# A change to a kernel

A Trainium2 kernel in raw Bass. Each change is traced through the code before it is run; then its result is given, and at the end why.

## The inputs

From the reference program:

~~~python
D_MODEL = 1024
BATCH = 1
SEQ = 512
DEPTH = 1
HEAD_DIM = 64
N_HEADS_A = 4
N_HEADS_C = 4
N_HEADS_D = 4
CONV_CH = 4 * HEAD_DIM
CONV_K = 3
MIX_WIDTH = (N_HEADS_A + N_HEADS_C + N_HEADS_D) * HEAD_DIM + CONV_CH
N_GROUPS = MIX_WIDTH // HEAD_DIM
BLOCK = 128
CMP_LEN = 32
CMP_STRIDE = 16
CMP_HIDDEN = 256
SEL_BLOCK = 64
N_SELECT = 16
NSA_WINDOW = 512
N_NSA_BRANCH = 3
DILATED_CONFIGS = ((128, 1), (512, 4), (2048, 16))
D_FF = -(-(8 * D_MODEL) // (3 * 256)) * 256
A_COLS = N_HEADS_A * HEAD_DIM + 6 * HEAD_DIM + N_NSA_BRANCH * N_HEADS_A
IN_COLS = A_COLS + 3 * CONV_CH + 3 * N_HEADS_C * HEAD_DIM + 3 * N_HEADS_D * HEAD_DIM
NEG_INF = -1e30
FORCE_SCORE = 1e6
RMS_EPS = 1e-6
DEPTH_2 = 4
N_MIXERS = 4
N_A = (DEPTH_2 + 3) // 4
N_B = (DEPTH_2 + 2) // 4
N_C = (DEPTH_2 + 1) // 4
N_D = DEPTH_2 // 4
A_HEADS = 4
A_DV = D_MODEL // A_HEADS
A_DK = A_DV // 2
A_CHUNK = 64
A_IN = 2 * A_HEADS * A_DK + 2 * A_HEADS * A_DV + 2 * A_HEADS
B_HEAD_DIM = 64
B_WINDOW = 128
def setup_inputs(seed=0):
    out = dict(first_inputs(seed))
    for name, value in second_inputs(seed + 1).items():
        if name != "x":
            out[name + "_2"] = value
    return out
def setup_inputs(seed=0):
    import zlib
    import numpy as np
    out = dict(_drawn_inputs(seed))
    spreads = {}
    factors = {'g_q_nsa': 8.0,
     'g_k_cmp': 8.0,
     'g_k_slc': 8.0,
     'g_k_win': 8.0,
     'pe_k_cmp': 6.171,
     'g_q_dil': 8.0,
     'g_k_dil': 6.82,
     'g_out': 3.294,
     'g_ffn': 4.542,
     'ada_b_2': 5.364,
     'mlstm_norm_2': 64.0,
     'swa_sinks_2': 8.0,
     'hgrn_lower_bounds_2': 5.836,
     'hgrn_norm_2': 8.0,
     'diff_norm_2': 31.824}
    for name, (base, spread) in spreads.items():
        noise = np.random.default_rng([zlib.crc32(name.encode()), seed]).standard_normal(out[name].shape)
        drawn = base * np.exp(spread * noise) if base else spread * noise
        out[name] = jnp.asarray(drawn.astype(out[name].dtype))
    for name, factor in factors.items():
        out[name] = (out[name] * factor).astype(out[name].dtype)
    return out
~~~

## The kernel

This version passes the check below. Parts that the changes do not touch are left out, as marked.

~~~python
from collections import namedtuple
from contextlib import ExitStack, contextmanager
import numpy as np
import concourse.bass as bass
import concourse.mybir as mybir
F32 = mybir.dt.float32
F32R = mybir.dt.float32r
I32 = mybir.dt.int32
ACT = mybir.ActivationFunctionType
ALU = mybir.AluOpType
AX_X = mybir.AxisListType.X
P = 128
S = 512
D = 1024
DT = D // P
HD = 64
FF = 2816
FT = FF // P
TT = S // P
SLOT = 8 * P
RING = 4
LEAD = 4
EARLY = 3
ADA_RING = 2
CMP_LEN, CMP_STRIDE = 32, 16
NCMP = (S - CMP_LEN) // CMP_STRIDE + 1
NSA_HEADS = 4
NEG = -1e30
BIG = 3e38
ALPHA = 8 ** 0.25
LAYERS = 4
PARTS = ["first", 0, 1, 2, 3]
LAM_INIT = [0.8 - 0.6 * float(np.exp(-0.3 * i)) for i in range(LAYERS)]
ROPE_THETA = 500000.0
SCALE = HD ** -0.5
SLOPES = [2.0 ** -(i + 1) for i in range(8)]
SLOPES_A, SLOPES_D = SLOPES[0::2], SLOPES[1::2]
W_IN_COLS = np.cumsum([0, 256, 64, 64, 64, 64, 64, 64, 12, 256, 256, 256, 256, 256, 256, 256, 256, 256])
(C_QA, C_KC, C_VC, C_KS, C_VS, C_KW, C_VW, C_GT, C_CB, C_CC, C_CU,
 C_QC, C_KCC, C_VCC, C_QD, C_KD, C_VD) = (int(v) for v in W_IN_COLS[:-1])
FIRST_TILES = ([C_QA, C_QA + P, C_CB, C_CB + P, C_QC, C_QC + P, C_QD, C_QD + P, C_KC, C_KS, C_KW,
                C_CC, C_CC + P, C_CU, C_CU + P, C_KCC, C_KCC + P, C_KD, C_KD + P])
FIRST_VALUES = [C_VCC, C_VCC + P, C_VD, C_VD + P]
MLSTM_TILES = [c for h in range(4) for c in (h * P, 512 + h * P)]
MLSTM_VALUES = [1024 + j * P for j in range(8)]
SWA_ORDER = [8, 0, 1, 2, 3, 4, 5, 6, 7]
SWA_TILES = [j * P for j in SWA_ORDER]
SWA_VALUES = [9 * P]
HGRN_TILES = [j * P for j in range(16)]
HGRN_VALUES = [2048 + j * P for j in range(8)]
DIFF_ORDER = [*range(8, 16), *range(8)]
DIFF_TILES = [j * P for j in DIFF_ORDER]
DIFF_VALUES = [2048 + j * P for j in range(8)]
VALUES_AND_BLOCKS = "bbvbbbvbbbvv"
TILE_ORDER = {1: SWA_ORDER, 3: DIFF_ORDER}
ROPE_PARTNER = [*range(8, 16), *range(8), *range(16, 32)]
IN_PROJ = {"first": (FIRST_TILES, FIRST_VALUES), 0: (MLSTM_TILES, MLSTM_VALUES), 1: (SWA_TILES, SWA_VALUES),
# ... lines 58 to 64 stand in the diff
    counted = {}
    for step in HG_STEPS:
        for hd, lv in step:
            if lv in levels:
                counted[hd, lv] = len(counted) + 1
    return counted
def hg_tiles(level):
    apart = max(HG_WIDTH[level], 32) if level > 5 else 0
# ... lines 73 to 81 stand in the diff
NORM_SUMS = {"first": 7, 0: 2, 3: 0}
NORM_COLS = {"in": 2 * TT, "first": 2 * TT, 0: TT, 2: TT, 3: TT}
NORM_EARLY = {"in": 4, "first": 7, 0: 3, 2: 6, 3: 6}
NORM_SPREAD = {"first": (2, 4), 0: (4, 5), 2: (4, 5), 3: (4, 5)}
COLS = {}
def _columns():
    at = 0
    for name, width in [("g_mix", 8), ("g_ffn", 8), ("g_out", 8), ("g_q_nsa", 1), ("g_k_slc", 1), ("g_k_win", 1),
                        ("g_k_cmp", 1), ("g_q_dil", 1), ("g_k_dil", 1), ("conv_w", 6), ("pe", 32), ("gate_w", 96),
                        ("b_gate", 12), ("w2", 256), ("ada_b", 192), ("ln_g", 64), ("ln_b", 64),
                        ("mlstm_gw", 64), ("mlstm_b", 2), ("mlstm_norm", 8), ("sinks", 16), ("lower", 32),
                        ("hgrn_norm", 8), ("diff_norm", 1), ("diff_lambda", 256)]:
        COLS[name] = (at, width)
        at += width
    return at
NCOLS = _columns()
KEPT = {"ident": 128, "ones": 128, "block64": 128, "eps6": 1, "tiny": 1, "eps6_32": 1, "eps5": 1}
LAYER_CONST = 1024
BIG_CONST = 3 * S
def constants():
    p, f = np.arange(P)[:, None], np.arange(P)[None, :]
    u = np.arange(S)[None, :]
    ident = (p == f).astype(np.float32)
    kept = np.concatenate([ident, np.ones((P, P)), (p // HD == f // HD) / HD, np.full((P, 1), 1e-6),
                           np.full((P, 1), 1e-19), np.full((P, 1), 32 * 32 * 1e-6), np.full((P, 1), 1e-5)], 1).astype(np.float32)
    dist = p + (S - P) - u
    causal = np.where(dist >= 0, 0.0, NEG)
    mult = (dist <= 128).astype(int) + (dist % 4 == 0) + (dist % 16 == 0)
    logmult = np.where((dist >= 0) & (mult > 0), np.log(np.maximum(mult, 1)) / SCALE, NEG)
    big = np.concatenate([dist, causal, logmult], 1).astype(np.float32)
    layer = np.zeros((5, P, LAYER_CONST), np.float32)
    t = np.arange(TT)[:, None] * P
    dc = (p[:, :, None] + t[None]) - (np.arange(NCMP) * CMP_STRIDE + CMP_LEN - 1)[None, None, :]
    dc = dc.reshape(P, TT * NCMP)
    layer[0, :, 0:124] = dc
    layer[0, :, 124:248] = dc >= 0
    layer[0, :, 248:372] = np.where(dc >= 0, 0.0, NEG)
    layer[0, :, 384:512] = p >= f
    layer[0, :, 512:640] = p < f
    layer[0, :, 640:768] = np.where(p < f, 0.0, NEG)
    layer[0, :, 768:896] = (p % 32 == 16 * (f // HD))
    layer[1, :, 768:896] = layer[4, :, 768:896] = layer[3, :, 896:] = (p % 32 == 0)
    for h in range(4):
        layer[1, h, h * P:(h + 1) * P] = 1.0
    layer[1, :, 512:640] = np.where(p <= f, 0.0, -NEG)
    inv = np.zeros((P, 1), np.float32)
    for b in (0, HD):
        for j in range(16):
            inv[b + j, 0] = np.float32(-1.0 if j < 8 else 1.0) * np.float32(ROPE_THETA) ** np.float32(-(j % 8) * 2.0 / 16)
    band = (P + p) - np.arange(2 * P)[None, :]
    for at in (2, 4):
        layer[at, :, 128:129] = inv
    layer[2, :, 256:512] = np.where((band >= 0) & (band < 128), 0.0, NEG)
    row, late = p % 32, f[:, 0:32]
    layer[3, :, 0:32] = row == late
    for lv in range(1, 6):
        b = 1 << (lv - 1)
        layer[3, :, lv * 32:(lv + 1) * 32] = (row // (2 * b) == late // (2 * b)) & (row % (2 * b) < b) & (late % (2 * b) >= b)
    layer[4, :, 256:768] = causal
    return kept, big, layer
PARTS_SPLIT = 3 * DT + FT
def mix_steps(part):
# ... lines 144 to 166 left out
def stream_length(parts):
    n = 0
    for part in parts:
        tiles, values = IN_PROJ[part]
        n += len(tiles) + len(values) + n_gates(part) + (8 if part == "first" else 0) + DT + 2 * FT + 3 * DT
    return n
def program(nc, xT, wstream, ada, cond, cols, kept, bigc, layerc, pos, yT, parts):
    slots_total = stream_length(parts)
    ctx = ExitStack()
    with ctx:
        base = 16512
        top = [0]
        def place(name, shape, dt, at=None):
# ... lines 180 to 197 left out
        kp = place("kept", [P, sum(KEPT.values())], F32)
# ... lines 199 to 220 left out
        for name, at, more in (("first", s1, h_at + 5 * S), ("late", big + 13312, big + 13312 + 3104)):
# ... lines 222 to 270 left out
        bank = [ctx.enter_context(nc.psum_tensor(f"bank{b}", [P, S], F32)) for b in range(8)]
# ... lines 272 to 316 left out
        names = ["const_loaded", "layer_const_loaded", "pos_loaded", "hi_done", "lo_done", "slot_used", "lin_free", "value_done",
# ... lines 318 to 322 left out
                 "gate_out", "blk_ready", "blk_hi_done", "blk_lo_done", "cmp_raw", "cmp_turned", "cmp_hidden", "cmp_act", "cmp_mm", "cmp_sq",
# ... lines 324 to 334 left out
        def job(q, k, width, bias_ap, values, sink=None, off=0, new_sink=False):
            return dict(q=q, k=k, w=width, bias=bias_ap, v=values, sink=sink, off=off, new_sink=new_sink)
# ... lines 337 to 438 left out
        def _(sp):
# ... lines 440 to 494 left out
            for at, part in enumerate(parts):
                tiles, values = IN_PROJ[part]
# ... lines 497 to 500 left out
                load_slots(len(tiles) + len(values) + n_gates(part))
# ... lines 502 to 513 left out
        def _(pool):
# ... lines 515 to 527 left out
            def hgrn():
                pool.wait_ge(sm.hg_ready, 1)
                for s, step in enumerate(HG_STEPS):
# ... lines 531 to 539 left out
                    if s in HG_LOW:
                        low(n["slot"])
                        n.add(slot=1)
            def input_low(tile, scaled, chunks=range(DT)):
                for c in chunks:
# ... lines 545 to 578 left out
            for at, part in enumerate(parts):
                tiles, values = IN_PROJ[part]
                inputs = len(tiles) + len(values) + n_gates(part) + (8 if part == "first" else 0)
# ... lines 582 to 613 left out
                if part == 2:
                    low_to(first_slot + len(tiles) + len(values) + LEAD)
# ... lines 616 to 624 left out
        def _(pe):
# ... lines 626 to 636 left out
            def m_tile(k, mt, i, step, mt_step, hi, lo, chunks, parts_from=None):
# ... lines 638 to 640 left out
                for s, m in enumerate(chunks):
                    if parts_from is not None:
                        pe.wait_ge(sm.part_lo, parts_from + c0 + m)
                    slot_products(k + s, i, step,
                                  [(bank[mt % 4][:, 0:hi.shape[2]], c, hi[:, c0 + c, :], lo[:, c0 + c, :])
                                   for c in range(m)], s == 0, s == len(chunks) - 1)
# ... lines 647 to 652 left out
            def linear(tiles, hi, lo, chunks, after_second=None):
                k, mt, per = n["slot"], n["mt"], len(chunks)
                done = 0
                if mt < 4:
                    for q in range(4):
                        m_tile(k + q * per, mt + q, 0, 0, 0, hi, lo, chunks)
# ... lines 659 to 662 left out
                if count:
                    with loop(pe, count) as i:
                        for q in range(4):
                            m_tile(k + (done + q) * per, mt + done + q, i, 4 * per, 4, hi, lo, chunks)
                for q in range(done + 4 * count, tiles):
                    m_tile(k + q * per, mt + q, 0, 0, 0, hi, lo, chunks)
# ... lines 669 to 732 left out
            def residual_tiles(done, hi, lo, chunks, sums, parts_from=None):
                k, mt, per = n["slot"], n["mt"], len(chunks)
                summed = 0
                for q in range(done, DT + 1):
                    if q < DT:
                        m_tile(k + (q - done) * per, mt + q - done, 0, 0, 0, hi, lo, chunks,
# ... lines 739 to 1019 left out
            def stick_breaking():
# ... lines 1021 to 1036 left out
                def values(hd):
                    e, b = hd % 2, HD * (hd % 2)
                    wait(pe, sm.st_out, hd - 1)
                    pe.wait_ge(sm.st_attn, hd + 1)
                    for j in range(TT):
                        op = mm(bank[6 + e][b:b + HD, j * P:S], first_v[:, j, hd * HD:(hd + 1) * HD],
                                st_z[e][:, SO[j]:SO[j] + CW[j]], start=j == 0, stop=j == TT - 1)
                    op.then_inc(sm.st_pv, 1)
# ... lines 1045 to 1052 left out
                values(0)
                scores(3)
                values(1)
                suffixes(2)
                suffixes(3)
                values(2)
                values(3)
# ... lines 1060 to 1067 left out
            def gate_piece(g, out, chunks):
                k = n["slot"] + g
                if chunks[0] == 0:
                    wait(pe, sm.gate_kept, n["gate"] + g)
                    pe.wait_ge(sm.lo_done, k + 1)
                r = k % RING
                for c in chunks:
                    mm(out, w_hi[r][:, c, :], h_hi[:, c, :], start=c == 0, stop=False)
                    mm(out, w_hi[r][:, c, :], h_lo[:, c, :], start=False, stop=False)
                    op = mm(out, w_lo[r][:, c, :], h_hi[:, c, :], start=False, stop=c == DT - 1)
                if chunks[-1] == DT - 1:
                    op.then_inc(sm.slot_used, 1)
# ... lines 1080 to 1083 left out
                        for at, row in ((0, 4), (16, 6)):
                            op = turn(bank[4][:, at + 4 * t:at + 4 * t + 4], ml_r[0:4, row, t * P:(t + 1) * P],
                                      ident[0:4, 0:4])
                    op.then_inc(sm.ml_turn, 1)
            score_at = [bank[1][:, 0:512], bank[3][:, 0:384], bank[4][:, 0:256], bank[3][:, 384:512]]
            def mlstm():
                items = out_norms(0)
                pe.wait_ge(sm.ml_w, 1)
                def scores(hd):
                    q, k = proj[:, 2 * hd, :], proj[:, 2 * hd + 1, :]
                    wait(pe, sm.ml_a, hd)
                    mm(bank[0][:, :], lc[0:4, hd * P:(hd + 1) * P], ml_r[0:4, 5, :], start=True, stop=True)
                    for j in range(TT):
                        op = mm(score_at[j], k[:, j * P:(j + 1) * P], q[:, j * P:S], start=True, stop=True)
                    op.then_inc(sm.ml_spread, 1)
                scores(0)
                for g in range(2):
                    gate_piece(g, bank[5][:, :], range(DT))
                for hd in range(4):
                    a = ml_a[hd % 2]
                    if hd < 3:
                        scores(hd + 1)
                    pe.wait_ge(sm.ml_a, hd + 1)
                    if hd == 3:
                        pe.wait_ge(sm.ml_ms, 1)
                    for t in range(TT):
                        for j in range(t + 1):
                            at = CO[j] + (t - j) * P
                            op = mm(ml_den[:, 4 * hd + t:4 * hd + t + 1], a[:, at:at + P], one, start=j == 0, stop=j == t)
                    op.then_inc(sm.ml_den, 1)
                    if hd == 3:
                        pe.wait_ge(sm.gate_kept, n["gate"] + 8)
                        for t in range(2):
                            out_spread(0, items, t)
                    wait(pe, sm.ml_out, 2 * hd)
                    for e in range(2):
                        for j in range(TT):
                            op = mm(bank[6 + e][:, j * P:S], ml_v[:, j, hd * 256 + e * P:hd * 256 + (e + 1) * P],
                                    a[:, CO[j]:CO[j] + CW[j]], start=j == 0, stop=j == TT - 1)
                        op.then_inc(sm.ml_num, 1)
                    if hd < 3:
                        gate_piece(2 * hd + 2, bank[5][:, :], range(DT))
                        if hd == 2:
                            pe.wait_ge(sm.ml_dd, 1)
                        group_sum(0, items, hd)
                        gate_piece(2 * hd + 3, bank[5][:, :], range(DT))
                n.add(slot=8, gate=8)
            def hgrn():
                def values(hd):
                    pe.wait_ge(sm.hg_unpacked, hd + 1)
                    pe.wait_ge(sm.hg_diag, HG_DIAG[hd, 7])
                    pe.wait_ge(sm.hg_wide, 2 * hd + 2)
                    wait(pe, sm.hg_out, hd - 1)
                    wait(pe, sm.g_kept, hd - 1)
                    for j in range(TT):
                        op = mm(bank[6 + hd % 2][:, j * P:S], hg_v[:, j, hd * P:(hd + 1) * P],
                                hg_p[hd % 2][:, j, 0:CW[j]], start=j == 0, stop=j == TT - 1)
                    op.then_inc(sm.hg_pv, 1)
                items = out_norms(2)
                pe.wait_ge(sm.hg_ready, 1)
                for s, step in enumerate(HG_STEPS):
                    if s - 1 in HG_SQUARE:
# ... lines 1146 to 1157 stand in the diff
                        if lv >= 2:
                            pe.wait_ge(sm.hg_early, HG_K[hd, lv])
                        if lv == 9:
                            wait(pe, sm.hg_wide, 2 * hd)
                            for j in range(2):
                                op = mm(bank[2][:, j * 256:(j + 1) * 256], kk[:, j * P:(j + 1) * P], qq[:, 256:S],
                                        start=True, stop=True)
                        elif lv == 8:
                            wait(pe, sm.hg_wide, 2 * hd - 1)
                            for j in (0, 2):
                                op = mm(bank[0][:, j * 64:j * 64 + P], kk[:, j * P:(j + 1) * P],
                                        qq[:, (j + 1) * P:(j + 2) * P], start=True, stop=True)
                        else:
                            m = HG_SLOT[hd, lv]
                            if m > 3:
                                user = HG_USER[m - 3]
                                if user in HG_PUT:
                                    pe.wait_ge(sm.hg_put, HG_PUT[user])
                                else:
                                    pe.wait_ge(sm.hg_diag, HG_DIAG[user])
                            for early, late, width in hg_tiles(lv):
                                row, at = early % P, late if lv > 5 else early // P * 32
                                op = mm(bank[3 + m % 3][row:row + width, at:at + width], kk[:, early:early + width],
                                        qq[:, late:late + width], start=True, stop=True)
                        op.then_inc(sm.hg_mm, 1)
                n.add(slot=8, gate=8)
                values(7)
                for t in range(2):
                    out_spread(2, items, t)
            def ffn(sums):
                early_tiles()
                linear(2 * FT - EARLY, h_hi, h_lo, [8])
                residual_tiles(0, hid_hi, hid_lo, [8, 8, 6], sums, parts_from=n["part"])
                n.add(part=FT)
            pe.wait_ge(sm.const_loaded, 48)
            for at, part in enumerate(parts):
                tiles, values = IN_PROJ[part]
                n.add(lc=2 if part == "first" else 1)
                if part == "first":
                    first_tile()
                    first_gates()
                    root_spread()
                    turn(bank[7][:, 0:P], rt[0][:, 0:P], ident).then_inc(sm.rms_turned, 1)
                    linear(len(tiles) - 1, h_hi, h_lo, [8], gate_turns)
                else:
                    early_tiles()
                    if part == 0:
                        mlstm_gates()
                    linear(len(tiles) - EARLY, h_hi, h_lo, [8])
                if part == "first":
                    first_values()
                else:
                    value_tiles(len(values), mlstm_rows if part == 0 else None)
                pe.wait_ge(sm.layer_const_loaded, 16 * n["lc"])
                pe.wait_ge(sm.lin_free, n["mt"])
                if part == "first":
                    first_mixer()
                elif part == 0:
                    mlstm()
                elif part == 1:
                    idle_products(6, 2)
                    pe.wait_ge(sm.mix_ready, n["mix"] + 1)
                    attention(swa_units(), AT["late"], side=(6,), dense=6)
# ... lines 1221 to 1237 left out
        def _(act):
# ... lines 1239 to 1407 left out
            def first_projections():
# ... lines 1409 to 1411 left out
                fn(gates, gates, ACT.Sigmoid).then_inc(sm.gate_out, 1)
# ... lines 1413 to 1472 left out
                    elif step == 14:
                        act.wait_ge(sm.att_out, 3 * TT)
                        group_squares("first", items, 6)
                    elif step == 17:
                        group_root("first", items, 0)
                attention(dil_units(), AT["first"], between)
            def rope_tables():
                n.add(rt=1)
                for f in range(2):
                    act.wait_ge(sm.rope_ang, 2 * n["rt"] - 1 + f)
                    fn(rope_cs[:, 1 - f, :], rope_cs[:, 1 - f, :], ACT.Sin).then_inc(sm.rope_ready, 1)
            def gate_evicted(g, at, out, function):
                act.wait_ge(sm.slot_used, n["slot"] + 1)
                fn(at, out, function).then_inc(sm.gate_kept, 1)
                split_ahead(1)
            def mlstm_gates():
                split_ahead(8)
                act.wait_ge(sm.ml_pre, 1)
                link(fn(ml_r[0:4, 2, :], ml_r[0:4, 1, :], ACT.Abs))
                link(fn(ml_r[0:4, 2, :], ml_r[0:4, 2, :], ACT.Exp, scale=-1.0))
                fn(ml_r[0:4, 2, :], ml_r[0:4, 2, :], ACT.Ln, bias=1.0).then_inc(sm.ml_log, 1)
                split_ahead(2)
                act.wait_ge(sm.ml_pre, 2)
                fn(ml_r[0:4, 6, :], ml_r[0:4, 2, :], ACT.Exp, scale=-1.0).then_inc(sm.ml_rows, 1)
                split_ahead(4)
                split_ahead(2)
            def mlstm():
                items = out_norms(0)
                act.wait_ge(sm.ml_w, 1)
                for hd in range(4):
                    act.wait_ge(sm.ml_diag, hd + 1)
                    for j in range(TT - 1):
                        fn(ml_e[:, CO[j] + P:CO[j] + CW[j]], bank[0][:, (j + 1) * P:S], ACT.Exp, scale=-1.0,
                           bias=ml_w[:, 4 * j + hd:4 * j + hd + 1])
                    for j in range(TT):
                        op = fn(ml_e[:, CO[j]:CO[j] + P], ml_d[:, j * P:(j + 1) * P], ACT.Exp, scale=-1.0,
                                bias=ml_w[:, 4 * j + hd:4 * j + hd + 1])
                    op.then_inc(sm.ml_exp, 1)
                    if hd:
                        act.wait_ge(sm.ml_out, 2 * hd)
                        group_squares(0, items, hd - 1)
                    gate_evicted(2 * hd, proj[:, 8 + 2 * hd, :], bank[5][:, :], ACT.Sigmoid)
                    gate_evicted(2 * hd + 1, proj[:, 9 + 2 * hd, :], bank[5][:, :], ACT.Sigmoid)
                n.add(gate=8)
                group_root(0, items, 0)
            def hgrn_gates():
                mt = n["mt"]
                split_ahead(8)
                act.wait_ge(sm.hg_lb, 1)
                fn(lb_w[:, 0:32], lb_w[:, 0:32], ACT.Exp).then_inc(sm.hg_lbe, 1)
                split_ahead(6)
                for h0 in (0, 4):
                    for hd in range(h0, h0 + 4):
                        act.wait_ge(sm.lin_free, mt + 9 + hd)
                        fn(hg_k[:, hd, :], proj[:, 8 + hd, :], ACT.Sigmoid, scale=-1.0)
                        fn(proj[:, 8 + hd, :], proj[:, 8 + hd, :], ACT.Sigmoid).then_inc(sm.hg_sig, 1)
                    split_ahead(2)
                split_ahead(6)
            def hgrn():
                def gate_out(g):
                    act.wait_ge(sm.hg_late, HG_Q[g, 2])
                    act.wait_ge(sm.hg_early, HG_K[g, 2])
# ... lines 1535 to 1542 stand in the diff
                            act.wait_ge(sm.hg_late, HG_Q[hd + 1, 3])
                            act.wait_ge(sm.hg_early, HG_K[hd + 1, 3])
                        act.wait_ge(sm.hg_out, hd + 1)
                        group_squares(2, items, hd)
                    for hd, lv in step:
                        weights = hg_p[hd % 2]
                        if lv in (6, 7):
                            level = bank[3 + HG_SLOT[hd, lv] % 3][:, :].rearrange("p (t q) -> p t q", t=TT)
                            act.wait_ge(sm.hg_mm, HG_MM[hd, lv])
                            if lv == 6:
                                wait(act, sm.hg_pv, hd - 1)
                                fn(weights[0:32, :, 32:64], level[0:32, :, 32:64], ACT.Copy)
                                fn(weights[64:96, :, 96:128], level[64:96, :, 96:128], ACT.Copy).then_inc(sm.hg_diag, 1)
                                act.wait_ge(sm.hg_put, HG_PUT[hd, 5])
                                for row in range(0, P, 32):
                                    op = fn(weights[row:row + 32, :, row:row + 32], hg_w[hd % 2][row:row + 32, :, :], ACT.Copy)
                                op.then_inc(sm.hg_unpacked, 1)
                            else:
                                fn(weights[0:64, :, 64:128], level[0:64, :, 64:128], ACT.Copy).then_inc(sm.hg_diag, 1)
                        elif lv == 8:
                            act.wait_ge(sm.hg_mm, HG_MM[hd, lv])
                            fn(weights[:, 0, 128:256], bank[0][:, 0:128], ACT.Copy)
                            fn(weights[:, 2, 128:256], bank[0][:, 128:256], ACT.Copy).then_inc(sm.hg_wide, 1)
                        elif lv == 9:
# ... lines 1567 to 1573 stand in the diff
                k, mt, m0, p0 = n["slot"], n["mt"], n["m"], n["part"]
                def up(q, i):
                    wait(act, sm.part_lo, p0 + q - 1 + 4 * i)
                    act.wait_ge(sm.slot_used, k + 2 * q + 1 + 8 * i)
                    fn(sil[q % 2], bank[(mt + 2 * q) % 4][:, :], ACT.Silu).then_inc(sm.sil_done, 1)
                    split(k + 2 * q + LEAD, i, 8)
                    split(k + 2 * q + 1 + LEAD, i, 8)
                    act.wait_ge(sm.lin_free, mt + 2 * q + 2 + 8 * i)
                    act.wait_ge(sm.const_loaded, 48)
                    fn(hid_hi[:, q + 4 * i, :], sil[q % 2], ACT.Copy).then_inc(sm.part_hi, 1)
                with act.Fori(0, 5) as i:
                    for q in range(4):
                        up(q, i)
                for q in range(20, 22):
                    up(q, 0)
                n.add(slot=2 * FT, mt=2 * FT, part=FT)
            sil = [lc[:, r * S:(r + 1) * S] for r in range(2)]
            act.wait_ge(sm.const_loaded, 48)
            def first_input():
                def square(c):
                    wait(act, sm.n_sum, c - 1)
                    fn(sq[c % 2][:, :], x[:, c, :], ACT.Square).then_inc(sm.n_sq, 1)
                def scaled_high(c):
                    fn(h_hi[:, c, :], x[:, c, :], ACT.Identity, scale=col("g_mix", c)).then_inc(sm.part_hi, 1)
                for squares, slot, highs in (((0, 1), None, (0, 1)), ((2, 3), 0, (2,)), ((4,), None, (3,)), ((), 1, (4,)),
                                             ((5,), None, (5, 6, 7)), ((), 2, ()), ((6, 7), 3, ())):
                    for c in squares:
                        square(c)
                    if slot == 3:
                        fn(act_spare, ones[:, 0:1], ACT.Sqrt)
                    if slot is not None:
                        split(slot)
                    for c in highs:
                        scaled_high(c)
                n.add(sq=DT, part=DT)
                act.wait_ge(sm.n_sum, DT)
                fn(rt[0][:, 0:P], bank[6][:, 0:P], ACT.Sqrt, bias=eps6_32, scale=32 * 32 / D).then_inc(sm.n_root, 1)
            for at, part in enumerate(parts):
                tiles, values = IN_PROJ[part]
                n.add(lc=2 if part == "first" else 1)
                if part == "first":
                    first_input()
                if part == "first":
                    cond_silu()
                if part == "first":
                    first_projections()
                elif part == 0:
                    mlstm_gates()
                elif part == 2:
                    hgrn_gates()
                elif part == 3:
                    split_ahead(12)
                    act.wait_ge(sm.lam_in, 1)
                    fn(lam_w[:, 2:4], lam_w[:, 0:2], ACT.Exp).then_inc(sm.lam_exp, 1)
                    split_ahead(len(tiles) + len(values) - 12)
                else:
                    split_ahead(len(tiles) + len(values))
                n.add(mt=len(tiles) + len(values))
                if part in ("first", 1):
                    fn(act_spare, ones[:, 0:1], ACT.Exp)
                act.wait_ge(sm.lin_free, n["mt"])
                act.wait_ge(sm.layer_const_loaded, 16 * n["lc"])
                if part == "first":
# ... lines 1637 to 1683 left out
        def _(dve):
# ... lines 1685 to 1766 left out
            def keep(tiles, values, between=lambda t: None, order=None, row=None):
# ... lines 1768 to 1775 left out
                if len(values) == 1:
                    v.tensor_copy(swa_v.rearrange("p t g d -> p (t g d)"), tile_done(1)[:, :]).then_inc(sm.lin_free, 1)
                else:
                    for t, out in enumerate(values):
# ... lines 1780 to 1995 left out
            def first_values():
# ... lines 1997 to 2014 left out
                dve.wait_ge(sm.gate_out, 1)
# ... lines 2016 to 2043 left out
            def stick_breaking():
# ... lines 2045 to 2060 left out
                def output(hd):
                    dve.wait_ge(sm.st_pv, hd + 1)
                    b = HD * (hd % 2)
                    v.tensor_copy(half(4 + hd // 2, hd), bank[6 + hd % 2][b:b + HD, :]).then_inc(sm.st_out, 1)
# ... lines 2065 to 2070 left out
                output(0)
                scaled(2)
                keep(2)
                output(1)
# ... lines 2075 to 2078 left out
                output(2)
                output(3)
# ... lines 2081 to 2142 left out
            def mlstm():
# ... lines 2144 to 2156 left out
                def output(hd):
                    for e in range(2):
                        dve.wait_ge(sm.ml_num, 2 * hd + e + 1)
                        v.tensor_copy(proj[:, 2 * hd + e, :], bank[6 + e][:, :]).then_inc(sm.ml_out, 1)
# ... lines 2161 to 2176 left out
                def before(t):
                    if t == 1:
                        sizes(1)
                        output(3)
# ... lines 2181 to 2185 left out
                for hd in range(3):
                    diagonal(hd + 1)
                    output(hd)
# ... lines 2189 to 2201 left out
                                    col("lower", 0, 32).rearrange("p (l c) -> p l c", l=4),
                                    top.unsqueeze(1).to_broadcast([P, 4, 8]), ALU.subtract).then_inc(sm.hg_lb, 1)
                elif t == 12:
                    dve.wait_ge(sm.hg_lbe, 1)
                    link(v.tensor_reduce(top, e.rearrange("p (l c) -> p c l", l=4), AX_X, ALU.add))
                    v.tensor_tensor(lb, e[:, 8:16], e[:, 16:24], ALU.add)
                    v.tensor_tensor(one_lb, e[:, 0:8], e[:, 24:32], ALU.add)
                    link(v.reciprocal(top, top))
                    v.tensor_tensor(lb, lb, top, ALU.mult)
                    link(v.tensor_tensor(one_lb, one_lb, top, ALU.mult))
                elif t == 15:
                    for hd in range(8):
                        f = proj[:, 8 + hd, :]
                        dve.wait_ge(sm.hg_sig, hd + 1)
                        v.tensor_scalar(hg_k[:, hd, :], hg_k[:, hd, :], one_lb[:, hd:hd + 1], None, ALU.mult)
                        op = v.tensor_scalar(f, f, one_lb[:, hd:hd + 1], lb[:, hd:hd + 1], ALU.mult, ALU.add)
                    link(op)
                    for b in (2, 4, 8, 16):
                        pairs = hg_pow[b // 2].rearrange("p (n h) -> p n h", h=2)
                        link(v.tensor_tensor(hg_pow[b], pairs[:, :, 0], pairs[:, :, 1], ALU.mult))
                elif t == 19:
                    for weights in hg_p:
                        for j in range(TT):
                            v.memset(weights[:, j, 0:P], 0.0)
                    for packed in hg_w:
                        v.memset(packed[:, :, :], 0.0)
                    for b in (32, 64, 128):
                        pairs = hg_pow[b // 2].rearrange("p (n h) -> p n h", h=2)
                        op = v.tensor_tensor(hg_pow[b], pairs[:, :, 0], pairs[:, :, 1], ALU.mult)
                        if b < 128:
                            link(op)
                    op.then_inc(sm.hg_ready, 1)
                    dve.wait_ge(sm.hg_ready, 1)
            def hgrn():
                def late_update(hd, lv):
                    if lv == 0:
                        return
                    wait(dve, sm.hg_mm, HG_MM[hd, lv - 1])
                    if lv == 1:
                        late, factor = proj[:, hd, :], proj[:, 8 + hd, :]
                    else:
                        b = HG_WIDTH[lv - 1]
                        late, factor = halves(proj[:, hd, :], b)[1], hg_factor(hd, b, 0)
                        if lv == 9:
                            late, factor = late[:, 1:2, :], factor[:, 1:2, :]
                    v.tensor_tensor(late, late, factor, ALU.mult).then_inc(sm.hg_late, 1)
                def put(hd, lv):
                    if lv >= 6:
                        return
                    dve.wait_ge(sm.hg_mm, HG_MM[hd, lv])
                    wait(dve, sm.hg_put, HG_PUT[hd, lv] - 1)
                    if lv == 0:
                        wait(dve, sm.hg_unpacked, hd - 1)
                    mask = lc[:, lv * 32:(lv + 1) * 32]
                    v.copy_predicated(hg_w[hd % 2][:, :, :],
                                      mask.bitcast(I32).unsqueeze(1).to_broadcast([P, TT, 32]),
                                      bank[3 + HG_SLOT[hd, lv] % 3][:, 0:P].rearrange("p (t q) -> p t q", t=TT)
                                      ).then_inc(sm.hg_put, 1)
                def keep_sum(hd):
                    dve.wait_ge(sm.g_sum, n["gsum"] + hd + 1)
                    v.tensor_copy(norm_columns(2, hd, hd + 1), norm_sums(2, hd, hd + 1)).then_inc(sm.g_kept, 1)
                def output(hd):
# ... lines 2264 to 2276 stand in the diff
                keep_sum(6)
                group_inverse(2, items, 0)
                output(7)
                n.add(slot=8)
                group_norm(items, 0, NORM_SPREAD[2])
                group_norms(2, items, lambda t: keep_sum(7) if t == 3 else None)
            def lambdas():
                a = col("diff_lambda", 0, 256).rearrange("p (l d) -> p l d", l=4)
                prod = small[:, 0:128].rearrange("p (l d) -> p l d", l=2)
                link(v.tensor_tensor(prod, a[:, 0:4:2, :], a[:, 1:4:2, :], ALU.mult))
                v.tensor_reduce(lam_w[:, 0:2], prod, AX_X, ALU.add).then_inc(sm.lam_in, 1)
                v.tensor_scalar(lam_w[:, 5:6], col("diff_norm"), 1.0 - LAM_INIT[3], None, ALU.mult)
            def lambda_out():
                dve.wait_ge(sm.lam_exp, 1)
                link(v.tensor_tensor(lam, lam_w[:, 3:4], lam_w[:, 2:3], ALU.subtract))
                link(v.tensor_scalar(lam, lam, -LAM_INIT[3], None, ALU.add))
            def ffn(ahead, layer):
                k, mt, p0, s0, a0, cg = n["slot"], n["mt"], n["part"], n["sil"], n["ada"], n["cg"]
                def ada_slot(a, kc, i):
                    dve.wait_ge(ada_loaded[a % ADA_RING], 16 * (a // ADA_RING + 1) + 64 * i)
                    w = ada_raw[a % ADA_RING][:, :]
                    v.tensor_tensor_reduce(w, w, cond_row[:, :], 1.0, 0.0, ALU.mult, ALU.add,
                                           ada_part[:, kc:kc + 1]).then_inc(sm.ada_used, 1)
                def ada_out(g, i):
                    dve.wait_ge(sm.ada_used, a0 + 8 * g + 8 + 8 * i)
                    v.tensor_tensor(mod[ahead % 2][:, bass.ds(8 * g + 8 * i, 8)], ada_part[:, :],
                                    co[:, bass.ds(COLS["ada_b"][0] + 48 * ahead + 8 * g + 8 * i, 8)],
                                    ALU.add).then_inc(sm.ada_mod, 1)
                    dve.wait_ge(sm.ada_mod, cg + g + 1 + i)
                def up(q, i):
                    dve.wait_ge(sm.sil_done, s0 + q + 1 + 4 * i)
                    dve.wait_ge(sm.slot_used, k + 2 * q + 2 + 8 * i)
                    v.tensor_tensor(sil[q % 2], bank[(mt + 2 * q + 1) % 4][:, :], sil[q % 2],
                                    ALU.mult).then_inc(sm.lin_free, 2)
                    dve.wait_ge(sm.part_hi, p0 + q + 1 + 4 * i)
                    v.tensor_tensor(hid_lo[:, q + 4 * i, :], sil[q % 2], hid_hi[:, q + 4 * i, :].bitcast(F32),
                                    ALU.subtract).then_inc(sm.part_lo, 1)
                if ahead is not None:
                    n.add(cond=1)
                    dve.wait_ge(sm.cond_done, n["cond"])
                with dve.Fori(0, 5) as i:
                    for q in range(4):
                        if ahead is not None:
                            ada_slot(a0 + 2 * q, 2 * q, i)
                            ada_slot(a0 + 2 * q + 1, 2 * q + 1, i)
                        up(q, i)
                    if ahead is not None:
                        ada_out(0, i)
                for q in range(20, 22):
                    if ahead is not None:
                        for kc in range(4 * (q - 20), 4 * (q - 20) + 4):
                            ada_slot(a0 + 40 + kc, kc, 0)
                    up(q, 0)
                if ahead is not None:
                    ada_out(5, 0)
                    n.add(ada=48, cg=6)
                    dve.wait_ge(sm.ada_mod, n["cg"])
                    more = mod[ahead % 2][:, :].rearrange("p (s k) -> p s k", s=2)[:, :, 8:24]
                    link(v.tensor_scalar(more, more, 1.0, None, ALU.add))
                n.add(slot=2 * FT, mt=2 * FT, part=FT, sil=FT)
            sil = [lc[:, r * S:(r + 1) * S] for r in range(2)]
            dve.wait_ge(sm.const_loaded, 48)
# ... lines 2339 to 2346 left out
            for at, part in enumerate(parts):
                tiles, values = IN_PROJ[part]
# ... lines 2349 to 2409 left out
def weight_stream(a, parts):
    out = []
    every = [j * P for j in range(DT)]
    for part in parts:
# ... lines 2414 to 2420 left out
        tiles, values = IN_PROJ[part]
        out += slot_rows(w_in, tiles)
        kinds = {"v": slot_rows(w_in, values) if len(values) < TT else []}
        if len(values) >= TT:
            for g in range(0, len(values), TT):
                w = np.concatenate([w_in[:, c:c + P] for c in values[g:g + TT]], 1)
# ... lines 2427 to 2491 left out
~~~

## The check

Each version is built for the chip and then run in the instruction-level simulator with its race detector on. The run must end, and the outputs must be finite and agree with the reference within bounds. A version can fail by a data race, a semaphore race, a deadlock, NaN or inf, wrong values, a read of memory that it has not written, or a refusal by the build. The simulator fills memory that was never written with NaN and refuses most reads of bytes that still belong to an earlier tile.

## Change 1, to the kernel above

~~~diff
--- before.py
+++ after.py
@@ -58,7 +58,7 @@
            2: (HGRN_TILES, HGRN_VALUES), 3: (DIFF_TILES, DIFF_VALUES)}
 GATE_TILES = {0: [2048 + j * P for j in range(8)], 2: [3072 + j * P for j in range(8)]}
 HG_WIDTH = [0, 1, 2, 4, 8, 16, 32, 64, 128, 256]
-HG_APART = 5
+HG_APART = 4
 HG_STEPS = [[(hd, s - HG_APART * hd) for hd in range(8) if 0 <= s - HG_APART * hd < len(HG_WIDTH)]
             for s in range(HG_APART * 7 + len(HG_WIDTH))]
 def hg_count(levels):
@@ -73,9 +73,10 @@
     width = apart or 32
     return [(at, at + apart, width) for at in range(0, S, 2 * width if apart else width)]
 HG_GATE_AT = [HG_APART * (g + g // 4) + 1 for g in range(8)]
-HG_GATE = {HG_GATE_AT[g] + q: (g, (2 * q, 2 * q + 1)) for g in range(8) for q in range(4)}
-HG_LOW = [HG_GATE_AT[g] + 6 for g in range(7)]
-HG_SQUARE = {HG_APART * (hd + 2) + 3: hd for hd in range(7)}
+HG_GATE = {HG_GATE_AT[g] + q: (g, tuple(range(3 * q, min(3 * q + 3, DT)))) for g in range(8) for q in range(3)}
+HG_LOW = [HG_GATE_AT[g] + 5 for g in range(7)]
+HG_VALUES = {HG_APART * hd + 11: hd for hd in range(7)}
+HG_SQUARE = {s + 1: hd for s, hd in HG_VALUES.items()}
 HG_MM, HG_Q, HG_K, HG_SLOT = (hg_count(levels) for levels in (range(10), range(1, 10), range(2, 10), range(8)))
 HG_PUT, HG_DIAG = hg_count(range(6)), hg_count((6, 7))
 HG_USER = {m: which for which, m in HG_SLOT.items()}
@@ -1146,12 +1147,15 @@
                         group_sum(2, items, HG_SQUARE[s - 1])
                     g, chunks = HG_GATE.get(s, (0, ()))
                     if chunks:
-                        gate_piece(g, bank[1][:, :], chunks[0:1])
-                    if s % HG_APART == 0 and s >= 2 * HG_APART:
-                        values(s // HG_APART - 2)
+                        gate_piece(g, bank[1][:, :], chunks[0:1] if len(step) > 1 else chunks)
+                    if s in HG_VALUES:
+                        values(HG_VALUES[s])
                     for place_of, (hd, lv) in enumerate(step):
-                        if chunks and place_of == len(step) - 1:
-                            gate_piece(g, bank[1][:, :], chunks[1:2])
+                        if place_of:
+                            rest = chunks[1:] if place_of == len(step) - 1 else chunks[1:2]
+                            chunks = chunks[:1] + chunks[1 + len(rest):]
+                            if rest:
+                                gate_piece(g, bank[1][:, :], rest)
                         kk, qq = hg_k[:, hd, :], proj[:, hd, :]
                         if lv >= 1:
                             pe.wait_ge(sm.hg_late, HG_Q[hd, lv])
@@ -1535,8 +1539,8 @@
                     gate_evicted(g, hg_gate_at[g], bank[1][:, :], ACT.Silu)
                 items = out_norms(2)
                 for s, step in enumerate(HG_STEPS):
-                    if s - 4 in HG_GATE_AT:
-                        gate_out(HG_GATE_AT.index(s - 4))
+                    if s - 3 in HG_GATE_AT:
+                        gate_out(HG_GATE_AT.index(s - 3))
                     if s in HG_SQUARE:
                         hd = HG_SQUARE[s]
                         if hd in (0, 2):
@@ -1567,7 +1571,6 @@
                             act.wait_ge(sm.hg_mm, HG_MM[hd, lv])
                             fn(weights[:, 0, 256:512], bank[2][:, 0:256], ACT.Copy)
                             fn(weights[:, 1, 128:384], bank[2][:, 256:512], ACT.Copy).then_inc(sm.hg_wide, 1)
-                gate_out(7)
                 n.add(gate=8)
                 group_root(2, items, 0)
             def ffn():
@@ -2264,13 +2267,13 @@
                     dve.wait_ge(sm.hg_pv, hd + 1)
                     v.tensor_copy(proj[:, hd, :], bank[6 + hd % 2][:, :]).then_inc(sm.hg_out, 1)
                 for s, step in enumerate(HG_STEPS):
-                    for at in range(2):
+                    for at in range(3):
                         if at < len(step):
                             late_update(*step[at])
                         if s and at < len(HG_STEPS[s - 1]):
                             put(*HG_STEPS[s - 1][at])
-                    if s % HG_APART == 1 and s > 2 * HG_APART:
-                        output(s // HG_APART - 2)
+                    if s - 1 in HG_VALUES:
+                        output(HG_VALUES[s - 1])
                     if s - 2 in HG_SQUARE:
                         keep_sum(HG_SQUARE[s - 2])
                 items = out_norms(2)
~~~

### Trace

1. Hunks in diff order.
 - `HG_APART = 4`: reshapes `HG_STEPS` and counts made from it (`HG_MM`, `HG_Q`, `HG_K`, `HG_SLOT`, `HG_PUT`).
 - `HG_GATE`, `HG_LOW`, `HG_VALUES`, `HG_SQUARE`: positions of gate pieces (bank 1), Pool splits, value products (banks 6, 7) and squares.
 - PE: gate chunks are dealt out between level products, and `values` moves.
 - ACT: `gate_out` at `s - 3`, and the tail `gate_out(7)` removed (`slot_used`, `gate_kept`).
 - DVE: up to three entries per step, and `output` moves (`hg_late`, `hg_put`, `hg_out`).

2. Step table. There are 4*7+10 = 38 steps, 0 to 37. Step 0 is [(0,0)]. Step 4 is [(0,4),(1,0)]. Step 8 is [(0,8),(1,4),(2,0)], step 9 [(0,9),(1,5),(2,1)], step 10 [(1,6),(2,2)], step 37 [(7,9)]. At most three entries occur, and `for at in range(3)` covers them. In a three-entry step the first is level 8 or 9, so a middle step still takes only two of the slots in banks 3 to 5.

3. Are all scheduled actions inside 0 to 37? `HG_GATE_AT` = 1, 5, 9, 13, 21, 25, 29, 33; gate pieces end at 35. `HG_LOW` = 6, 10, 14, 18, 26, 30, 34, still seven entries. `HG_VALUES` = 11, 15, ..., 35 for heads 0 to 6. `HG_SQUARE` = 12, ..., 36. `group_sum` runs at 13, ..., 37. `output` runs at 12, ..., 36. `keep_sum` runs at 14, ..., 34 for heads 0 to 5; head 6 would be step 38, and the standing `keep_sum(6)` after the loop takes it. `gate_out` runs at 4, 8, 12, 16, 24, 28, 32, 36; the eighth is inside the loop, so the removed tail call is replaced once. Nothing is lost or doubled.

4. Does each gate receive chunks 0 to 7 once, in order? For s=1 the step has one entry, so all of (0,1,2) goes at once. For s=5, two entries: (0,), then at `place_of` 1 it is last and `rest` is (1,2). For s=9, three entries: (0,), then `rest` = (1,) and `chunks` becomes (0,2), then `rest` = (2,). For s=35, (6,) then (7,). Chunks (6,7) under three entries would leave an empty `rest`, guarded by `if rest`. For empty `chunks`, slicing gives () throughout. `start=c == 0`, `stop=c == DT - 1` and the single `slot_used` increment on a call ending in 7 all hold, and the `gate_kept` wait comes only with chunk 0.

5. Can another matmul disturb the open group in bank 1? The Trainium skill's PSUM page says `first_mm` clears bits over its own bank and quadrants. Level products go to banks 0, 2 and 3 to 5, and values to 6 and 7. Where `norm_sums` lies is left out; its group already interleaved with open gates. The next gate waits `gate_kept`, n+g: gate 1 starts at 5 and gate 0 is evicted at ACT step 4. Nothing printed disturbs it.

6. Slot banks. `m > 3` waits on the user of m-3. In the middle, step 9: (1,5) waits on the second slot of step 7, (1,3), put in DVE step 8; (2,1) waits on (1,4), put in DVE step 9 at `at`=1, before `late_update(2,1)`. Step 10: (2,2) waits on (1,5), put at `at`=1 of step 10. Step 8: (2,0) waits on `HG_DIAG[0,7]`, from ACT step 7. Every producer needs PE only up to the previous step, so there is no cycle here.

7. Do counters rise in the order the tables count? DVE issues `late_update(*step[at])` with `at` ascending, matching `HG_Q`, and `put` over the previous step ascending, matching `HG_PUT`. In step 10, prev = [(0,9),(1,5),(2,1)]: nothing, put(1,5), put(2,1). ACT reaches (hd,6) at 4hd+6 and (hd,7) next, matching `HG_DIAG`. `hg_wide` rises at 4hd+8 and 4hd+9, and the next head's at 4hd+12, so 2hd+1 and 2hd+2 remain exact.

8. Three heads now overlap, while `hg_p` and `hg_w` have two copies. Head 2 writes `hg_w[0]` first in `put(2,0)`, behind `hg_unpacked` 1, from ACT step 6. `hg_p[0]` is next written at (2,6), ACT step 14, behind `wait(act, sm.hg_pv, hd - 1)` = 1, which is `values(0)` at PE step 11. Head 2 at levels 0 and 1 does not write `hg_p`. Bank 0 at level 8 waits `hg_wide` 2hd-1 and bank 2 at level 9 waits 2hd, the reads by the preceding head. Each reuse has its own wait.

9. Banks 6 and 7. `values(2)` at step 19 waits `hg_out` 1 (`output(0)`, DVE 12) and `g_kept` 1 (`keep_sum(0)`, DVE 14). `keep_sum(0)` needs `group_sum` at PE 13, which needs squares at ACT 12, which need `output(0)`, which needs `values(0)` at PE 11. Its own needs are `hg_wide` 2 from ACT step 9, `hg_diag` 2 from ACT step 7 and `hg_unpacked` 1 from ACT step 6. The chain only goes forward. At the end `values(7)` needs `hg_out` 6 (DVE 32), `g_kept` 6 (DVE 34) and `hg_wide` 16 (ACT 37), none behind it.

10. `output(hd)` overwrites `proj[:, hd, :]`. Could level 9 still be reading it as `qq`? That product is PE step 4hd+9, `values` is 4hd+11, and the Trainium skill's TensorE page states that matmuls complete in program order, so `hg_pv` covers it.

11. Gate eviction one step earlier: `gate_out(0)` at ACT 4 waits `slot_used`, raised at PE 3, and `HG_Q[0,2]`, `HG_K[0,2]` from step 2; `gate_out(7)` at 36 waits for head 7 level 2, step 30. The unprinted target buffer keeps those explicit waits. Pool's split at 6 follows the `split_ahead(1)` at ACT 4. Gate 7's low half comes from Pool step 18, long before PE 33. Square waits `HG_Q[hd + 1, 3]` (steps 7 and 15) precede ACT 12 and 20. Pool's own step loop is left out; whether it takes three entries is not visible.

12. Weighing. Counts, bank reuse and loop ends all agree. The riskiest new access is a third head writing `hg_w[0]` while head 0 is unfinished, closed by `wait(dve, sm.hg_unpacked, hd - 1)`. What remains is the unprinted Pool loop and norm buffers. The forecast is that the check is met.

Verdict before the run: it passes the check (chance of passing: 86 in 100).

### Result

The version passed the check. It also gave the right result on a Trainium2 chip.

## Why change 1 passed

A near version deadlocked:

~~~text
DeadlockException: Deadlock detected!
simulate(): machine quiescent with 19 timeline(s) still parked — deadlock:
  core 0 I-16727: parked on SemWait { wait: SyncWait { sync_type: semaphore, id: 105, ant_name: Some("slot_used"), wait_mode: sem_ge_imm, wait_value: Some(318), wait_reg: None }, receive_overhead_ns: 8 }
  core 0 I-20713: parked on SemWait { wait: SyncWait { sync_type: semaphore, id: 213, ant_name: Some("hg_mm"), wait_mode: sem_ge_imm, wait_value: Some(7), wait_reg: None }, receive_overhead_ns: 7 }
[cut]
~~~

From that version to this one:

~~~diff
--- before.py
+++ after.py
@@ -1148,5 +1148,5 @@
                     g, chunks = HG_GATE.get(s, (0, ()))
                     if chunks:
-                        gate_piece(g, bank[1][:, :], chunks[0:1])
+                        gate_piece(g, bank[1][:, :], chunks[0:1] if len(step) > 1 else chunks)
                     if s in HG_VALUES:
                         values(HG_VALUES[s])
@@ -1572,5 +1572,4 @@
                             fn(weights[:, 0, 256:512], bank[2][:, 0:256], ACT.Copy)
                             fn(weights[:, 1, 128:384], bank[2][:, 256:512], ACT.Copy).then_inc(sm.hg_wide, 1)
-                gate_out(7)
                 n.add(gate=8)
                 group_root(2, items, 0)
~~~

The easiest place to break is a gate piece in a step with one entry. `rest` is issued only under `if place_of:`, so a one-entry step never reaches it. Steps 1, 2, 3, 34 and 35 carry chunks and have one entry. `chunks[0:1] if len(step) > 1 else chunks` issues the whole tuple there.

The near version passed `chunks[0:1]` always. Steps 1 to 3 then issued only chunks 0, 3 and 6 of gate 0. Chunk 7 never ran, so `if chunks[-1] == DT - 1:` never raised `slot_used`. Slots before gate 0 of part 2 number 107 + 100 + 86 + 24 = 317 (taking `n_gates` as the lengths in `GATE_TILES`), so its eviction waits for 318, the value in the message.

ACT parks in `gate_out(0)` at step 4. PE at step 5 opens gate 1, which waits for `gate_kept`, before product (0,5). That product is number 7 in `HG_MM`, and DVE's `late_update(0, 6)` waits for it: the message's `hg_mm` 7. The pairing of instruction ids with engines is likely, since the message names only semaphores. The deciding rule comes from the code: one increment per gate, attached to chunk 7.

The trace in hindsight. The forecast was right. Step 4 decided it, by running s=1 through the one-entry branch and finding all of (0,1,2) issued.

Step 4 is false at "For s=35, (6,) then (7,)": step 35 is [(7,7)] alone, so (6,7) goes in one call. Gate 7's `slot_used` therefore rests on the same branch as gate 0's.

Steps 5 and 11 rested partly on left-out lines: where `norm_sums` lies, the gate's target buffer, and Pool's step loop. The clean run with the race detector settles those doubts for the simulator, and the right result on the chip shows no harm there.

To carry over. When pieces of an accumulation are dealt out between the entries of a schedule step, list the steps with only one entry and check that the last chunk, which carries the increment, is still issued there.
